# A change to a kernel

A Trainium2 kernel in Tile for eight cores. Each change is traced through the code before it is run; then its result is given, and at the end why.

## The inputs

From the reference program:

~~~python
D_MODEL = 1024
BATCH = 1
SEQ = 2048
DEPTH = 2
CHUNK = 64
N_EVEN = (DEPTH + 1) // 2
N_ODD = DEPTH // 2
A_WIDTH = D_MODEL // 2
A_HEAD_DIM = 128
A_HEADS = A_WIDTH // A_HEAD_DIM
A_SUB = 8
A_NSUB = CHUNK // A_SUB
B_WIDTH = D_MODEL // 2
B_HEAD_DIM = 64
B_HEADS = B_WIDTH // B_HEAD_DIM
B_DECAY_LORA = 64
B_ICL_LORA = 64
B_VRES_LORA = 32
C_WIDTH = D_MODEL
C_BLOCKS = 4
C_BLOCK_DIM = C_WIDTH // C_BLOCKS
C_CONV = 4
C_POW = 8.0
EVEN_SPLITS = (A_WIDTH, 2 * A_WIDTH, 3 * A_WIDTH, 4 * A_WIDTH, 4 * A_WIDTH + B_WIDTH, 4 * A_WIDTH + 2 * B_WIDTH, 4 * A_WIDTH + 3 * B_WIDTH, 4 * A_WIDTH + 4 * B_WIDTH)
EVEN_COLS = 4 * A_WIDTH + 5 * B_WIDTH
ODD_COLS = 2 * C_WIDTH
DEEPNORM_ALPHA = (2.0 * DEPTH) ** 0.25
DEEPNORM_BETA = (8.0 * DEPTH) ** -0.25
LN_EPS = 1e-5
RMS_EPS = 1e-6
B_GN_EPS = B_HEAD_DIM * 1e-5
kernel_name = 'hybrid_hgrn2_rwkv7_rglru_deepnorm_encoder'
_first_inputs = setup_float32
_narrow_inputs = setup_float32
~~~

The reference program's inputs, by name, type and shape, before any split over the cores:

~~~text
x: bfloat16 [1, 2048, 1024]
c: bfloat16 [1, 1024]
ada_w: bfloat16 [2, 1024, 3072]
ada_b: bfloat16 [2, 3072]
ln_g: bfloat16 [2, 1024]
ln_b: bfloat16 [2, 1024]
ev_w_in: bfloat16 [1, 1024, 4608]
ev_w_out: bfloat16 [1, 1024, 1024]
a_lb_logits: bfloat16 [1, 512]
a_norm_g: bfloat16 [1, 512]
b_mu: bfloat16 [1, 5, 512]
b_w0: bfloat16 [1, 512]
b_w1: bfloat16 [1, 512, 64]
b_w2: bfloat16 [1, 64, 512]
b_a0: bfloat16 [1, 512]
b_a1: bfloat16 [1, 512, 64]
b_a2: bfloat16 [1, 64, 512]
b_kk: bfloat16 [1, 512]
b_ka: bfloat16 [1, 512]
b_rk: bfloat16 [1, 8, 64]
b_gn_g: bfloat16 [1, 512]
b_gn_b: bfloat16 [1, 512]
b_vmu: bfloat16 [0, 512]
b_v0: bfloat16 [0, 512]
b_v1: bfloat16 [0, 512, 32]
b_v2: bfloat16 [0, 32, 512]
od_w_in: bfloat16 [1, 1024, 2048]
od_conv_w: bfloat16 [1, 4, 1024]
od_conv_b: bfloat16 [1, 1024]
od_wa: bfloat16 [1, 4, 256, 256]
od_ba: bfloat16 [1, 4, 256]
od_wx: bfloat16 [1, 4, 256, 256]
od_bx: bfloat16 [1, 4, 256]
od_lam: bfloat16 [1, 1024]
od_w_out: bfloat16 [1, 1024, 1024]
~~~

## The kernel

This version passes the check below. Parts that the changes do not touch are left out, as marked.

~~~python
import ml_dtypes
import numpy as np
import concourse.bass as bass
from concourse import mybir
ACT = mybir.ActivationFunctionType
ALU = mybir.AluOpType
AX = mybir.AxisListType
BF = mybir.dt.bfloat16
F32 = mybir.dt.float32
U16 = mybir.dt.uint16
GROUPS = [list(range(8))]
SQRT2 = 2.0 ** 0.5
EXPM05 = float(np.exp(-0.5))
LEVELS_A = (1, 2, 4, 8, 16)
LEVELS_B = (1, 2, 4, 8, 16, 32, 64)
def input_shard_spec():
    ax = ("core_a", "core_b", "hbm")
    r = {"ada_w": (None, None, ax), "ada_b": (None, ax), "b_rk": (None, ax, None), "b_w2": (None, None, ax), "b_a2": (None, None, ax)}
    for nm in ("b_w0", "b_a0", "b_kk", "b_ka", "b_gn_g", "b_gn_b"):
        r[nm] = (None, ax)
    return r
def _constants():
    p = np.arange(128)[:, None]
    f = np.arange(128)[None, :]
    eye = (p == f).astype(np.float32)
    strict = (p < f).astype(np.float32)
    incl = (p <= f).astype(np.float32)
    bd = ((p // 64) == (f // 64)).astype(np.float32)
    bd2 = ((p // 64) == np.arange(2)[None, :]).astype(np.float32)
    eye64 = ((p % 64) == np.arange(64)[None, :]).astype(np.float32)
    c16 = np.concatenate([eye, strict, incl, strict, incl, bd, bd2, eye64], 1)
    ma = []
    s, t = p % 32, np.arange(32)[None, :]
    ma.append(s == t)
    for m in LEVELS_A:
        ma.append(((s // m) % 2 == 0) & (t // m == s // m + 1))
    mb, mbt = [], []
    for m in LEVELS_B:
        up = ((p // m) % 2 == 0) & (f // m == p // m + 1)
        mb.append(up)
        pass
    cu = np.concatenate(ma + mb, 1).astype(np.uint16)
    cf = np.concatenate([eye, np.tile((np.arange(8) % 2)[None, :], (128, 1))], 1).astype(np.float32)
    return c16.astype(ml_dtypes.bfloat16), cu, cf
def kernel(tc, ins, outs):
    nc = tc.nc
    V, S, G, T = nc.vector, nc.scalar, nc.gpsimd, nc.tensor
    pid = nc.partition_id()
    head = pid // 2
    par = pid % 2
    c16n, cun, cfn = _constants()
    def tt(out, a, b, op=ALU.mult, e=None):
        (e or V).tensor_tensor(out=out, in0=a, in1=b, op=op)
    def ts(out, a, s1, s2=None, op0=ALU.mult, op1=ALU.add, e=None):
        if s2 is None:
            (e or V).tensor_scalar(out=out, in0=a, scalar1=s1, scalar2=None, op0=op0)
        else:
            (e or V).tensor_scalar(out=out, in0=a, scalar1=s1, scalar2=s2, op0=op0, op1=op1)
    def stt(out, a, s, b, op0=ALU.mult, op1=ALU.add):
        V.scalar_tensor_tensor(out=out, in0=a, scalar=s, in1=b, op0=op0, op1=op1)
    def act(out, a, f, bias=None, scale=None):
        kw = {}
        if bias is not None:
            kw["bias"] = bias
        if scale is not None:
            kw["scale"] = scale
        S.activation(out=out, in_=a, func=f, **kw)
    from contextlib import ExitStack
    with ExitStack() as es:
        sp = es.enter_context(tc.sbuf_pool(name="sp", bufs=1))
        CLS = [(2064, 13), (4224, 10), (8192, 4), (16384, 4)]
        CLSA = [(2048, 8), (4608, 2)]
        SHARED = ("GT", "hp", "wl", "gAt0", "gAt1", "yc", "yn", "CAH", "cxa", "tr", "sin")
        class Pool:
            def __init__(self, cls, pre):
                self.cls, self.pre = cls, pre
            def tile(self, shape, dt, name=None, tag=None):
                n = 4 if dt == F32 else 2
                for d in shape[1:]:
                    n *= d
                if name in SHARED:
                    flat = sp.tile([128, 512], BF, name=name, tag="c1024", bufs=6)
                    v = flat[0:shape[0], 0:n // 2]
                    v = v.bitcast(dt) if dt != BF else v
                    nm = "abcdef"[:len(shape) - 1]
                    return v.rearrange("p (" + " ".join(nm) + ") -> p " + " ".join(nm), **{a: d for a, d in zip(nm, shape[1:])}) if len(shape) > 2 else v
                if n <= 1024:
                    return sp.tile(list(shape), dt, name=name, **({"tag": tag} if tag else {}))
                for sz, bufs in self.cls:
                    if n <= sz:
                        flat = sp.tile([128, sz // 2], BF, name=name, tag=f"{self.pre}{sz}", bufs=bufs)
                        v = flat[0:shape[0], 0:n // 2]
                        if dt != BF:
                            v = v.bitcast(dt)
                        if len(shape) > 2:
                            nm = "abcdef"[:len(shape) - 1]
                            v = v.rearrange("p (" + " ".join(nm) + ") -> p " + " ".join(nm), **{a: d for a, d in zip(nm, shape[1:])})
                        return v
                raise ValueError((name, n))
        cp = sb = Pool(CLS, "c")
        ap_ = Pool(CLSA, "a")
        pz = es.enter_context(tc.psum_pool(name="pz", bufs=6))
        pa = es.enter_context(tc.psum_pool(name="pa", bufs=2))
        def sml(dt=F32, shape=(128, 512)):
            return pz.tile(list(shape), dt, name="sml", tag="sml")
        def smlA(dt=F32, shape=(128, 512)):
            return pa.tile(list(shape), dt, name="smlA", tag="smlA")
        def big(shape=(128, 512), f=None):
            return [(f or sml)(shape=shape) for _ in range(2)]
        def sa_(shape, dt=BF, name="t"):
            return ap_.tile(list(shape), dt, name=name)
        def st(shape, dt=BF, name="t"):
            return sb.tile(list(shape), dt, name=name)
        ld_ = nc.sync.dma_start
        la_ = nc.scalar.dma_start
        cT = cp.tile([128, 8], BF, name="cT")
        SM1 = cp.tile([14, 128], BF, name="SM1")
        cI = cp.tile([128, 128], BF, name="cI")
        ada = cp.tile([128, 2, 8, 384], BF, name="ada")
        xo = cp.tile([128, 2, 1024], BF, name="xo")
        VR = cp.tile([8, 2, 64], BF, name="VR")
        xs = ins["x"][0].rearrange("(c r p) d -> p c r d", p=128, c=2)
        adw = [ins["ada_w"][l].rearrange("(k p) n -> p k n", p=128) for l in range(2)]
        ld_(out=cT[:], in_=ins["c"][0].rearrange("(k p) -> p k", p=128))
        for h in range(2):
            la_(out=ada[:, 0, 4 * h:4 * h + 4], in_=adw[0][:, 4 * h:4 * h + 4])
        ld_(out=cI[:], in_=nc.inline_tensor(np.ascontiguousarray(c16n[:, 0:128]), name="cid")[:])
        ld_(out=SM1[0:6, :], in_=ins["ada_b"].rearrange("l (g p) -> (l g) p", p=128))
        ld_(out=SM1[6:14, :], in_=ins["b_mu"][0][3:5].rearrange("q (m p) -> (q m) p", p=128))
        ld_(out=VR[0:3], in_=ins["b_mu"][0][0:3, bass.ds(pid * 64, 64)].unsqueeze(1).broadcast_to([3, 2, 64]))
        for i, nm in enumerate(("b_w0", "b_a0", "b_kk", "b_ka")):
            ld_(out=VR[3 + i:4 + i], in_=ins[nm][:, :].unsqueeze(1).broadcast_to([1, 2, 64]))
        ld_(out=VR[7:8], in_=ins["b_rk"][0].unsqueeze(1).broadcast_to([1, 2, 64]))
        for c in range(2):
            la_(out=xo[:, c, :], in_=xs[:, c, bass.ds(pid, 1), :].rearrange("p r d -> p (r d)"))
        wB = cp.tile([128, 8, 4, 64], BF, name="wB")
        wl = cp.tile([128, 4, 2, 64], BF, name="wl")
        wz = cp.tile([128, 8, 512], BF, name="wz")
        lo2 = cp.tile([128, 64], BF, name="lo2")
        c16 = cp.tile([128, c16n.shape[1] - 128], BF, name="c16")
        cf = cp.tile([128, cfn.shape[1]], F32, name="cf")
        cu = cp.tile([128, cun.shape[1]], U16, name="cu")
        ev = ins["ev_w_in"][0].rearrange("(k p) n -> p k n", p=128)
        evB = [ev[:, :, o:o + 512] for o in (2048, 2560, 3072, 4096)]
        evA = ev[:, :, 0:2048].rearrange("p k (q n) -> p k q n", q=4)
        def loads_after_mod0(mo):
            V.tensor_copy(out=wB[0:1, 0, 0, 0:1], in_=mo[0:1, 0:1])
            with tc.manual_schedule(engines={mybir.EngineType.SP}):
                for q in range(3):
                    ld_(out=wB[:, :, q, :], in_=evB[q][:, :, bass.ds(pid * 64, 64)])
        ident = cI[:]
        mask4 = c16[:, 0:512].rearrange("p (a b) -> p a b", a=4)
        bdones = c16[:, 512:640]
        bd2 = c16[:, 640:642]
        eye64 = c16[:, 642:706]
        mA = [cu[:, 32 * i:32 * i + 32] for i in range(6)]
        mB = [cu[:, 192 + 128 * i:192 + 128 * i + 128] for i in range(7)]
        identf = cf[:, 0:128]
        epsc = cp.tile([128, 3], F32, name="epsc")
        G.memset(epsc[:, 0:1], 64e-5)
        G.memset(epsc[:, 1:2], 1e-6)
        G.memset(epsc[:, 2:3], 0.5e-5)
        psm = sml(BF, (128, 16))
        T.transpose(psm[:, 0:14], SM1[:], ident[0:14, 0:14])
        sm1 = cp.tile([128, 14], BF, name="sm1")
        V.tensor_copy(out=sm1[:], in_=psm[:, 0:14])
        adab = sm1[:, 0:6].rearrange("p (l g) -> p l g", l=2)
        muz = sm1[:, 6:14].rearrange("p (q m) -> p q m", q=2)
        cth = cp.tile([128, 8], F32, name="cth")
        cond = cp.tile([128, 8], BF, name="cond")
        act(cth[:], cT[:], ACT.Tanh, scale=0.5)
        stt(cth[:], cth[:], 1.0, cT[:], op0=ALU.add, op1=ALU.mult)
        ts(cond[:], cth[:], 0.5)
        mods = [None, None]
        def modulation(l):
            pm = sml(shape=(128, 4))
            for i in range(3):
                for k in range(8):
                    T.matmul(pm[:, i:i + 1], lhsT=ada[:, l, k, 128 * i:128 * i + 128], rhs=cond[:, k:k + 1], start=(k == 0), stop=(k == 7))
            mo = cp.tile([128, 4], F32, name=f"mo{l}")
            V.memset(mo[:, 3:4], 0.0)
            tt(mo[:, 0:3], pm[:, 0:3], adab[:, l, :], ALU.add)
            if l == 0:
                loads_after_mod0(mo)
            me = cp.tile([128, 8, 4], F32, name=f"me{l}")
            with tc.collective(replica_groups=GROUPS, shared_outs=[me[:]], sems=1) as cc:
                inc = cc.remote_dma_broadcast_einops(me[:], mo[:], remote_sem=cc.sems[0], repeat="R p f -> S p R f")
                cc.wait_inc(cc.sems[0], inc, acquire=[me[:]])
            md = cp.tile([128, 24], F32, name=f"md{l}")
            V.tensor_copy(out=md[:].rearrange("p (r i) -> p r i", i=3), in_=me[:, :, 0:3])
            ts(md[:, 8:24], md[:, 8:24], 1.0, op0=ALU.add)
            mods[l] = md
            return md
        md = modulation(0)
        hTo = cp.tile([128, 8, 2, 128], BF, name="hTo")
        pxs = []
        for h in range(2):
            px = sml(BF, (128, 4, 2, 128))
            for kk in range(4):
                for c in range(2):
                    T.transpose(px[:, kk, c, :], xo[:, c, 128 * (4 * h + kk):128 * (4 * h + kk) + 128], ident)
            for kk in range(4):
                k = 4 * h + kk
                if kk % 2:
                    act(hTo[:, k], px[:, kk], ACT.Identity, scale=md[:, 8 + k:9 + k], bias=md[:, k:k + 1])
                else:
                    ts(hTo[:, k], px[:, kk], md[:, 8 + k:9 + k], md[:, k:k + 1])
        HH = [cp.tile([128, 2, 8, 2, 2, 128], BF, name=f"H{q}") for q in range(2)]
        H = [HH[q // 2][:, q % 2] for q in range(4)]
        with tc.collective(replica_groups=GROUPS, shared_outs=[h[:] for h in H], sems=4) as cc:
            for q in range(4):
                inc = cc.remote_dma_broadcast_einops(
                    H[q][:].rearrange("p r k c t -> p r (k c t)"), hTo[:, 2 * q:2 * q + 2].rearrange("p k c t -> p (k c t)"),
                    remote_sem=cc.sems[q], repeat="R p f -> S p R f")
                cc.wait_inc(cc.sems[q], inc, acquire=[H[q][:]])
        wA = cp.tile([128, 8, 4, 128], BF, name="wA")
        gnb = cp.tile([128, 2, 64], BF, name="gnb")
        ang = cp.tile([128, 128], BF, name="ang")
        SM2 = cp.tile([80, 128], BF, name="SM2")
        wo = [cp.tile([128, 8, 1024], BF, name="wo0"), None]
        lnr = cp.tile([128, 2, 2, 1024], BF, name="lnr")
        V.tensor_copy(out=wB[0:1, 0, 3, 0:1], in_=hTo[0:1, 7, 0, 0:1])
        with tc.manual_schedule(engines={mybir.EngineType.SP}):
            ld_(out=wB[:, :, 3, :], in_=evB[3][:, :, bass.ds(pid * 64, 64)])
            ld_(out=wl[:, :, 0, :], in_=ins["b_w1"][0].rearrange("(m p) n -> p m n", p=128))
            ld_(out=wl[:, :, 1, :], in_=ins["b_a1"][0].rearrange("(m p) n -> p m n", p=128))
# ... lines 227 to 242 left out
        U = []
        def bproj(grp):
            P = [big() for _ in grp]
            PH = None
# ... lines 247 to 252 left out
            if grp[0] == 0:
                PH = smlA(shape=(128, 4))
# ... lines 255 to 257 left out
            for i, q in enumerate(grp):
                if q < 3:
# ... lines 260 to 264 left out
                    U.append(u)
                else:
                    gth = st([128, 1024], F32, name="gth")
                    for n in range(2):
# ... lines 269 to 272 left out
        wl1 = cp.tile([128, 2, 4, 2, 64], BF, name="wl1")
# ... lines 274 to 276 left out
        PEQ = {mybir.EngineType.PE}
        with tc.manual_schedule(engines=PEQ):
# ... lines 279 to 281 left out
            vf = cp.tile([128, 8], F32, name="vf")
# ... lines 283 to 298 left out
        hall = st([128, 8, 2, 2, 128], name="hall")
        with tc.collective(replica_groups=GROUPS, shared_outs=[hall[:]], sems=1) as cc:
            inc = cc.remote_dma_broadcast_einops(hall[:].rearrange("p r j c t -> p r (j c t)"), hp[:].rearrange("p j c t -> p (j c t)"),
                                                 remote_sem=cc.sems[0], repeat="R p f -> S p R f")
            cc.wait_inc(cc.sems[0], inc, acquire=[hall[:]])
        V.tensor_copy(out=wo[0][0:1, 0, 0:1], in_=hp[0:1, 0, 0, 0:1])
        with tc.manual_schedule(engines={mybir.EngineType.SP}):
            ld_(out=wo[0][:], in_=ins["ev_w_out"][0].rearrange("(k p) n -> p k n", p=128))
            for l in range(2):
                for i, nm in enumerate(("ln_g", "ln_b")):
                    ld_(out=lnr[:, l, i, :], in_=ins[nm][l].unsqueeze(0).broadcast_to([128, 1024]))
        om = cp.tile([128, 3], F32, name="om")
# ... lines 311 to 319 left out
        nkk = cp.tile([128, 1], F32, name="nkk")
# ... lines 321 to 338 left out
        cvf = cp.tile([128, 10, 8], F32, name="cvf")
        V.tensor_copy(out=cvf[:].rearrange("p a b -> p (a b)"), in_=psc[:])
        hb = cp.tile([128, 2, 8], F32, name="hb")
        ts(hb[:], cvf[:, 5:7, :], 0.5)
        sp4 = cp.tile([128, 8], F32, name="sp4")
        sa = cp.tile([128, 8], F32, name="sa")
        nsp4 = cp.tile([128, 8], F32, name="nsp4")
# ... lines 346 to 352 left out
        ts(sp4[:], sp4[:], 4.0)
        with tc.manual_schedule(engines=PEQ):
            qh = sa_([128, 8, 128], name="qh")
            q0 = sa_([128, 8, 128], name="q0")
# ... lines 357 to 361 left out
            for n in range(2):
                sl = slice(512 * n, 512 * n + 512)
                for qi in range(2):
# ... lines 365 to 368 left out
                    if qi:
                        act(fA[:, sl], pp[:], ACT.Tanh, scale=0.5)
                    else:
                        act(q0f[:, sl], pp[:], ACT.Copy)
            ts(khf, fA[:], -0.5, 0.5)
# ... lines 374 to 384 left out
        half = cp.tile([128, 4], F32, name="half")
# ... lines 386 to 399 left out
        with tc.manual_schedule(engines=PEQ):
            iA = sa_([128, 8, 128], name="iA")
            gA = sa_([128, 8, 128], name="gA")
            for rh in range(4):
# ... lines 404 to 408 left out
                gAt = sb.tile([128, 2, 128], F32, name=f"gAt{rh % 2}", tag=f"gAt{rh % 2}")
# ... lines 410 to 415 left out
        rst = cp.tile([128, 8, 128], BF, name="rst")
# ... lines 417 to 421 left out
        cm = cp.tile([128, 8], F32, name="cm")
        V.tensor_copy(out=cm[:], in_=Bc[:, :, 63])
        gs_ = cp.tile([128, 8], F32, name="gs_")
# ... lines 425 to 432 left out
        ec0 = cp.tile([128, 1], F32, name="ec0")
        act(ec0[:], cm[:, 0:1], ACT.Exp)
        ecn = cp.tile([128, 8], F32, name="ecn")
# ... lines 436 to 442 left out
        AR = st([128, 8, 2, 128], name="AR")
        Bt = st([128, 8, 128], name="Bt")
        Kt = st([128, 8, 128], name="Kt")
        def jt(t):
            return t[:].rearrange("p (j t) -> p j t", j=8)
# ... lines 448 to 455 left out
        VG = st([128, 8, 2, 2, 64], name="VG")
# ... lines 457 to 463 left out
        RW = st([128, 2, 8, 2, 64], name="RW")
        TBK = st([128, 8, 2, 2, 64], name="TBK")
# ... lines 466 to 477 left out
        bs = cp.tile([128, 8, 2], F32, name="bs")
        V.tensor_copy(out=bs[:], in_=pbn[:])
        SC = st([128, 2, 8, 4, 128], name="SC")
        SCf = SC[:].rearrange("p c j q t -> p (c j) q t")
        strict, incl = mask4[:, 0:1, :].broadcast_to([128, 4, 128]), mask4[:, 1:2, :].broadcast_to([128, 4, 128])
        def score(ty):
            for g in range(4):
                gl = slice(4 * g, 4 * g + 4)
                ps = sml(shape=(128, 4, 128))
                for i in range(4):
                    j, pr = 4 * (g % 2) + i, slice(64 * (g // 2), 64 * (g // 2) + 64)
                    T.matmul(ps[:, i, :], lhsT=(Bt, Kt)[ty // 2][pr, j, :], rhs=AR[pr, j, ty % 2, :], start=True, stop=True)
                if ty % 2:
                    act(SCf[:, gl, ty, :], ps[:], ACT.Copy)
                    tt(SCf[:, gl, ty, :], SCf[:, gl, ty, :], incl, e=G)
                else:
                    tt(SCf[:, gl, ty, :], ps[:], strict)
        score(0)
        Y = st([128, 16, 128], name="Y")
        X = st([128, 16, 128], name="X")
        Q = st([128, 16, 128], name="Q")
# ... lines 499 to 501 left out
        for g in range(4):
            gl = slice(4 * g, 4 * g + 4)
            V.copy_predicated(out=Y[:, gl], mask=mB[0].unsqueeze(1).broadcast_to([128, 4, 128]), data=SCf[:, gl, 0, :])
            px = sml(BF, (128, 4, 128))
            for i in range(4):
                T.transpose(px[:, i, :], Y[:, 4 * g + i, :], ident)
            act(X[:, gl], px[:], ACT.Copy)
        def after_level(lv):
            if lv == 1:
                score(2)
            if lv == 2:
                mv_()
            if lv == 3:
                score(1)
            if lv == 4:
                score(3)
        def mv_():
            for c in range(2):
                pv = sml(shape=(128, 8, 64))
                for j in range(8):
                    T.matmul(pv[:, j, :], lhsT=SC[:, c, j, 2, :], rhs=VG[:, j, 0, c, :], start=True, stop=True)
                act(RW[:, c, :, 1, :], pv[:], ACT.Copy)
# ... lines 524 to 526 left out
        def gnw(i):
            return gnb[:, i, :].unsqueeze(1).unsqueeze(1).broadcast_to([128, 2, 8, 64])
        def gn_prep():
            tt(P1[:], gnw(0), gv, e=G)
            tt(P2[:], VG[:, :, 0].rearrange("p j c n -> p c j n"), bs[:].rearrange("p j c -> p c j").unsqueeze(3).broadcast_to([128, 2, 8, 64]), e=G)
            tt(P2[:], P2[:], gnw(1), ALU.add, e=G)
            tt(P2[:], P2[:], gv, e=G)
        def halves(t, m, odd):
            return t.rearrange("p (b two m) -> p b two m", two=2, m=m)[:, :, odd, :]
        def halves4(t, m, odd):
            return t.rearrange("p g (b two m) -> p g b two m", two=2, m=m)[:, :, :, odd, :]
        for lv in range(1, 7):
# ... lines 539 to 545 left out
            for g in range(4):
                gl = slice(4 * g, 4 * g + 4)
                py = sml(shape=(128, 4, 64 // m, m))
                for i in range(4):
                    T.matmul(py[:, i], lhsT=Q[:, 4 * g + i, :], rhs=halves(Y[:, 4 * g + i, :], m, 1), start=True, stop=True)
                V.copy_predicated(out=halves4(Y[:, gl], m, 1), mask=halves(mB[lv], m, 1).unsqueeze(1).broadcast_to([128, 4, 64 // m, m]), data=py[:])
            if lv < 6:
                m2 = 2 * m
                for g in range(4):
# ... lines 555 to 558 left out
                    if g % 2:
                        V.tensor_copy(out=halves4(X[:, gl], m2, 0), in_=px[:])
                    else:
                        act(halves4(X[:, gl], m2, 0), px[:], ACT.Copy)
            after_level(lv)
# ... lines 564 to 573 left out
        WZ = st([128, 16, 2, 64], name="WZ")
# ... lines 575 to 580 left out
        GT = st([128, 8, 64], name="GT")
        GH = st([128, 8, 64], F32, name="GH")
# ... lines 583 to 604 left out
        SBb = cp.tile([128, 8, 2, 64], BF, name="SBb")
        SBa = cp.tile([128, 8, 128], BF, name="SBa")
        for c in range(2):
            py = sml(shape=(128, 8, 64))
            pr = slice(64 * c, 64 * c + 64)
            for j in range(8):
# ... lines 611 to 617 left out
                if j < 7:
                    stt(Sall[pr, j + 1, :], pst[pr, :], gs_[pr, j:j + 1], GH[pr, j, :])
                else:
                    stt(T0[:], pst[pr, :], gs_[pr, j:j + 1], GH[pr, j, :])
                    psh = sml(shape=(128, 64))
# ... lines 623 to 626 left out
            s1 = cp.tile([128, 8], F32, name=f"s1{c}")
            s2 = cp.tile([128, 8], F32, name=f"s2{c}")
            m2 = cp.tile([128, 8], F32, name=f"m2{c}")
# ... lines 630 to 636 left out
            yc = sb.tile([128, 8, 64], BF, name="yc", tag="yc")
            yn = sb.tile([128, 8, 64], BF, name="yn", tag="yn")
            def bc(t):
                return t[:].unsqueeze(2).broadcast_to([128, 8, 64])
# ... lines 641 to 646 left out
        PT = sa_([128, 8, 128], name="PT")
        G.memset(PT[:], 0.0)
        def dscore(kk_, qq_, mask):
            pd = smlA(shape=(128, 8, 32))
            for r in range(8):
                for b in range(4):
                    T.matmul(pd[32 * b:32 * b + 32, r, :], lhsT=kk_[:, r, 32 * b:32 * b + 32], rhs=qq_[:, r, 32 * b:32 * b + 32], start=True, stop=True)
            V.copy_predicated(out=DGb[:], mask=mask.unsqueeze(1).broadcast_to([128, 8, 32]), data=pd[:])
        dscore(khA, q0, mA[0])
        D = fA[:]
        poff = None
        for li, m in enumerate((1, 2, 4, 8, 16, 32, 64)):
            nb = 1024 // (2 * m)
            if m <= 16:
                dscore(khA, qh, mA[li + 1])
            else:
                if poff is None:
                    poff = big((128, 4, 128), smlA)
# ... lines 665 to 673 left out
            Dn = ap_.tile([128, nb], F32, name=f"Dn{m}")
            tt(Dn[:], Dv[:, :, 0], Dv[:, :, 1])
            D = Dn[:]
# ... lines 677 to 684 left out
        KT = sa_([128, 8, 128], name="KT")
# ... lines 686 to 692 left out
        SL = sa_([128, 9, 128], F32, name="SL")
        G.memset(SL[:, 0, :], 0.0)
        cD = cp.tile([128, 9], F32, name="cD")
        flag = cp.tile([128, 1], F32, name="flag")
        V.tensor_copy(out=flag[:], in_=cf[:, bass.ds(pid + 128, 1)])
        V.tensor_copy(out=cD[:, 0:1], in_=flag[:])
        for r in range(8):
# ... lines 700 to 703 left out
        sall = sa_([128, 8, 128], name="sall")
        with tc.collective(replica_groups=GROUPS, shared_outs=[sall[:]], sems=1) as cc:
            inc = cc.remote_dma_broadcast_einops(sall[:], sfin[:], remote_sem=cc.sems[0], repeat="R p f -> S p R f")
            cc.wait_inc(cc.sems[0], inc, acquire=[sall[:]])
        sin = sa_([128, 128], F32, name="sin")
        V.tensor_copy(out=sin[:], in_=sall[:, bass.ds(head * 2, 1), :].rearrange("p r n -> p (r n)"))
# ... lines 710 to 719 left out
        os_ = cp.tile([128, 8], F32, name="os_")
# ... lines 721 to 723 left out
        on = sa_([128, 8, 128], name="on")
# ... lines 725 to 728 left out
        DW = st([128, 8, 4, 128], name="DW")
# ... lines 730 to 734 left out
        for i in range(2):
            w = cp.tile([128, 8, 1024], BF, name=f"w1{i}")
            nc.sync.dma_start(out=w[:], in_=ins["od_w_in"][0].rearrange("(k p) n -> p k n", p=128)[:, :, 1024 * i:1024 * i + 1024])
            w1.append(w)
        wo[1] = cp.tile([128, 8, 1024], BF, name="wo1")
        nc.sync.dma_start(out=wo[1][:], in_=ins["od_w_out"][0].rearrange("(k p) n -> p k n", p=128))
        wg = cp.tile([128, 2, 8, 256], BF, name="wg")
        for i, nm in enumerate(("od_wa", "od_wx")):
            nc.sync.dma_start(out=wg[:, i], in_=ins[nm][0].rearrange("g (m p) n -> p (g m) n", p=128))
        for l in range(1, 2):
            gb = big(f=smlA)
# ... lines 746 to 752 left out
        RCa = cp.tile([128, 8, 128], BF, name="RCa")
        RCb = cp.tile([128, 2, 8, 64], BF, name="RCb")
        with tc.collective(replica_groups=GROUPS, shared_outs=[RCa[:]], sems=1) as cc:
            inc = cc.remote_dma_broadcast_einops(RCa[:], SBa[:], remote_sem=cc.sems[0], rearrange="R p S f -> S p R f")
            cc.wait_inc(cc.sems[0], inc, acquire=[RCa[:]])
        with tc.collective(replica_groups=GROUPS, shared_outs=[RCb[:]], sems=1) as cc:
            inc = cc.remote_dma_broadcast_einops(RCb[:], SBb[:], remote_sem=cc.sems[0], rearrange="R p S c f -> S p c R f")
            cc.wait_inc(cc.sems[0], inc, acquire=[RCb[:]])
        def outproj(mix, xin, l, korder, each=None):
            py = [big() for _ in range(2)]
            for c in range(2):
                for n in range(2):
                    T.matmul(py[c][n][:], lhsT=ident, rhs=xin[:, c, 512 * n:512 * n + 512], start=True, stop=False)
            for k in korder:
                if each is not None:
                    each(k)
                for c in range(2):
                    for n in range(2):
                        T.matmul(py[c][n][:], lhsT=mix(k, c), rhs=wo[l][:, k, 512 * n:512 * n + 512], start=False, stop=(k == korder[-1]))
            return py
        def lnorm(py, l, xn, done=None):
            st6 = sb.tile([128, 2, 2, 6], F32, name="st6", tag="st6")
            mv = sb.tile([128, 2, 3], F32, name="mv", tag="mv")
            for c in range(2):
                for n in range(2):
                    V.bn_stats(out=st6[:, c, n, :], in_=py[c][n][:])
                V.bn_aggr(out=mv[:, c, 0:2], in_=st6[:, c].rearrange("p a b -> p (a b)"))
                act(mv[:, c, 1:2], mv[:, c, 1:2], ACT.Ln, bias=epsc[:, 2:3])
                act(mv[:, c, 1:2], mv[:, c, 1:2], ACT.Exp, scale=-0.5)
                stt(mv[:, c, 2:3], mv[:, c, 0:1], -1.0, mv[:, c, 1:2], op0=ALU.mult, op1=ALU.mult)
                act(xn[:, c, 0:512], py[c][0][:], ACT.Identity, scale=mv[:, c, 1:2], bias=mv[:, c, 2:3])
                ts(xn[:, c, 512:1024], py[c][1][:], mv[:, c, 0:1], mv[:, c, 1:2], op0=ALU.subtract, op1=ALU.mult)
                if done is not None:
                    done(c)
        mixT = st([128, 8, 2, 128], name="mixT")
        for kh_ in range(2):
            pt = sml(BF, (128, 4, 2, 128))
            for kk in range(4):
                for c in range(2):
                    if kh_ == 0:
                        src = RCa[:, 2 * kk + c, :]
                        T.transpose(pt[:, kk, c, :], src, ident)
                    else:
                        src = RCb[:, c, 2 * kk:2 * kk + 2, :].rearrange("p r f -> p (r f)")
                        T.transpose(pt[:, kk, c, :], src, ident)
            V.tensor_copy(out=mixT[:, 4 * kh_:4 * kh_ + 4, 0], in_=pt[:, :, 0])
            act(mixT[:, 4 * kh_:4 * kh_ + 4, 1], pt[:, :, 1], ACT.Copy)
        xn0 = st([128, 2, 1024], name="xn0")
        S.preload_act_table_set("natural_log_exp_and_others")
        lnorm(outproj(lambda k, c: mixT[:, k, c, :], xo, 0, range(8)), 0, xn0)
        a1 = cp.tile([128, 2, 8], F32, name="a1")
        tt(a1[:, 0, :], cv[:, 8, :], mods[1][:, 8:16])
        tt(a1[:, 1, :], cv[:, 9, :], mods[1][:, 8:16])
        tt(a1[:, 1, :], a1[:, 1, :], mods[1][:, 0:8], ALU.add)
        h1 = st([128, 8, 2, 131], name="h1")
        for kh_ in range(2):
            pt = sml(BF, (128, 4, 2, 128))
            for kk in range(4):
                for c in range(2):
                    T.transpose(pt[:, kk, c, :], xn0[:, c, 128 * (4 * kh_ + kk):128 * (4 * kh_ + kk) + 128], ident)
            for kk in range(4):
                k = 4 * kh_ + kk
                if kk % 2:
                    act(h1[:, k, :, 3:131], pt[:, kk], ACT.Identity, scale=a1[:, 0, k:k + 1], bias=a1[:, 1, k:k + 1])
                else:
                    ts(h1[:, k, :, 3:131], pt[:, kk], a1[:, 0, k:k + 1], a1[:, 1, k:k + 1])
        tail = st([128, 8, 2, 3], name="tail")
        V.tensor_copy(out=tail[:], in_=h1[:, :, :, 128:131])
        tr = st([128, 8, 48], name="tr")
        with tc.collective(replica_groups=GROUPS, shared_outs=[tr[:]], sems=1) as cc:
            inc = cc.remote_dma_broadcast_einops(tr[:], tail[:].rearrange("p m c f -> p (m c f)"), remote_sem=cc.sems[0], repeat="R p f -> S p R f")
            cc.wait_inc(cc.sems[0], inc, acquire=[tr[:]])
        HL = st([128, 17, 8, 3], name="HL")
        G.memset(HL[:, 0], 0.0)
        trv = tr[:].rearrange("p r (m c f) -> p r m c f", m=8, c=2)
        for c in range(2):
            V.tensor_copy(out=HL[:, 1 + 8 * c:9 + 8 * c], in_=trv[:, :, :, c, :])
        for c in range(2):
            V.tensor_copy(out=h1[:, :, c, 0:3], in_=HL[:, bass.ds(pid + 8 * c, 1)].rearrange("p r m f -> p (r m) f"))
        x1 = st([128, 2, 1024], name="x1")
        tt(x1[:], xn0[:], lnr[:, 0, 0, :].unsqueeze(1).broadcast_to([128, 2, 1024]), e=G)
        tt(x1[:], x1[:], lnr[:, 0, 1, :].unsqueeze(1).broadcast_to([128, 2, 1024]), ALU.add, e=G)
        XC = st([128, 8, 2, 132], name="XC")
        xcb = st([128, 8, 256], name="xcb")
        g1t = st([128, 8, 256], name="g1t")
        sg = st([128, 8, 256], name="sg")
        thg = st([128, 2, 8, 256], F32, name="thg")
        avT = st([128, 2, 8, 256], F32, name="avT")
        av, Tt = avT[:, 0], avT[:, 1]
        hs = st([128, 8, 256], F32, name="hs")
        a2 = hs
        gx = st([128, 8, 256], name="gx")
        ssum = cp.tile([128, 8, 2], F32, name="ssum")
        def proj(m0):
            pt = sml(shape=(128, 2, 256))
            for mm in range(2):
                m = m0 + mm
                for k in range(8):
                    T.matmul(pt[:, mm, :], lhsT=w1[m // 8][:, k, 128 * (m % 8):128 * (m % 8) + 128], rhs=h1[:, k, :, 3:131], start=(k == 0), stop=(k == 7))
            return pt
        def xproj(g):
            pt = proj(2 * g)
            act(XC[:, 2 * g:2 * g + 2, :, 3:131], pt[:].rearrange("p m (c t) -> p m c t", c=2), ACT.Copy)
        def halo():
            ph = smlA(shape=(128, 8, 2, 3))
            for m in range(8):
                for k in range(8):
                    T.matmul(ph[:, m], lhsT=w1[0][:, k, 128 * m:128 * m + 128], rhs=h1[:, k, :, 0:3], start=(k == 0), stop=(k == 7))
            V.tensor_copy(out=XC[:, :, :, 0:3], in_=ph[:])
        def gates(g):
            gl = slice(2 * g, 2 * g + 2)
            pc = sml(shape=(128, 2, 2, 128))
            for m_ in range(2):
                m = 2 * g + m_
                for kk in range(4):
                    T.matmul(pc[:, m_], lhsT=DW[:, m, kk, :], rhs=XC[:, m, :, kk:kk + 128], start=(kk == 0), stop=(kk == 3))
            for m_ in range(2):
                m = 2 * g + m_
                ts(xcb[:, m, :], pc[:, m_].rearrange("p c t -> p (c t)"), cvf[:, 4, m:m + 1], op0=ALU.add)
            for i in range(2):
                pgt = (sml, smlA)[i](shape=(128, 2, 256))
                for mo in range(2):
                    for mi in range(2):
                        T.matmul(pgt[:, mo, :], lhsT=wg[:, i, 2 * g + mi, 128 * mo:128 * mo + 128], rhs=xcb[:, 2 * g + mi, :], start=(mi == 0), stop=(mi == 1))
                for mo in range(2):
                    m = 2 * g + mo
                    act(thg[:, i, m, :], pgt[:, mo, :], ACT.Tanh, scale=0.5, bias=hb[:, i, m:m + 1])
                    if i == 0:
                        act(av[:, m, :], thg[:, 0, m, :], ACT.Exp, scale=nsp4[:, m:m + 1], bias=nsp4[:, m:m + 1])
                        act(Tt[:, m, :], thg[:, 0, m, :], ACT.Tanh, scale=sp4[:, m:m + 1], bias=sp4[:, m:m + 1])
            tt(a2[:, gl], av[:, gl], av[:, gl], e=G)
            V.tensor_reduce(out=ssum[:, gl], in_=thg[:, 0, gl].rearrange("p m (c t) -> p m c t", c=2), axis=AX.X, op=ALU.add)
            stt(Tt[:, gl], a2[:, gl], 1.0, Tt[:, gl], op0=ALU.add, op1=ALU.mult)
            stt(gx[:, gl], thg[:, 1, gl], 1.0, xcb[:, gl], op0=ALU.add, op1=ALU.mult)
        def gproj(g):
            pt = proj(8 + 2 * g)
            ml = slice(2 * g, 2 * g + 2)
            act(g1t[:, ml], pt[:], ACT.Tanh, scale=0.5)
            stt(sg[:, ml], g1t[:, ml], 1.0, pt[:], op0=ALU.add, op1=ALU.mult)
        with tc.manual_schedule(engines=PEQ):
            xproj(0)
            xproj(1)
            xproj(2)
            halo()
            gates(0)
            xproj(3)
            gates(1)
            gproj(0)
            gates(2)
            gproj(1)
            gates(3)
            gproj(2)
            gproj(3)
        a4 = av.rearrange("p m (c t) -> p m c t", c=2)
        u4 = Tt.rearrange("p m (c t) -> p m c t", c=2)
        as_ = cp.tile([128, 8, 2], F32, name="as_")
        V.tensor_copy(out=as_[:], in_=a4[:, :, :, 0])
        V.memset(a4[:, :, :, 0], 0.0)
        h4 = hs[:].rearrange("p m (c t) -> p m c t", c=2)
        def scan(g):
            gl = slice(2 * g, 2 * g + 2)
            V.tensor_tensor_scan(out=hs[:, gl].rearrange("p m t -> p (m t)"), data0=av[:, gl].rearrange("p m t -> p (m t)"),
                                 data1=Tt[:, gl].rearrange("p m t -> p (m t)"), initial=0.0, op0=ALU.mult, op1=ALU.add)
        for h in range(2):
            hl = slice(4 * h, 4 * h + 4)
            act(Tt[:, hl], Tt[:, hl], ACT.Sqrt, scale=0.25)
            for g in (2 * h, 2 * h + 1):
                gl = slice(2 * g, 2 * g + 2)
                tt(Tt[:, gl], Tt[:, gl], gx[:, gl])
                scan(g)
        cxo = cp.tile([128, 8, 2, 2], F32, name="cxo")
        ts(ssum[:], ssum[:], 128.0, op0=ALU.add)
        tt(ssum[:], ssum[:], nsp4[:].unsqueeze(2).broadcast_to([128, 8, 2]))
        act(cxo[:, :, :, 0], ssum[:], ACT.Exp)
        V.tensor_copy(out=cxo[:, :, :, 1], in_=h4[:, :, :, 127])
        cxa = cp.tile([128, 8, 32], F32, name="cxa")
        with tc.collective(replica_groups=GROUPS, shared_outs=[cxa[:]], sems=1) as cc:
            inc = cc.remote_dma_broadcast_einops(cxa[:], cxo[:].rearrange("p m c q -> p (m c q)"), remote_sem=cc.sems[0], repeat="R p f -> S p R f")
            cc.wait_inc(cc.sems[0], inc, acquire=[cxa[:]])
        cxv = cxa[:].rearrange("p r (m c q) -> p q m c r", m=8, c=2)
        CAH = cp.tile([128, 2, 8, 2, 8], F32, name="CAH")
        for q in range(2):
            for c in range(2):
                V.tensor_copy(out=CAH[:, q, :, c, :], in_=cxv[:, q, :, c, :])
        V.memset(CAH[:, 0, :, 0, 0:1], 0.0)
        PHs = cp.tile([128, 8, 17], F32, name="PHs")
        V.memset(PHs[:, :, 0:1], 0.0)
        PHo = cp.tile([128, 8, 16], F32, name="PHo")
        V.tensor_tensor_scan(out=PHo[:].rearrange("p m s -> p (m s)"), data0=CAH[:, 0].rearrange("p m c r -> p (m c r)"),
                             data1=CAH[:, 1].rearrange("p m c r -> p (m c r)"), initial=0.0, op0=ALU.mult, op1=ALU.add)
        V.tensor_copy(out=PHs[:, :, 1:17], in_=PHo[:])
        hin = cp.tile([128, 8, 2], F32, name="hin")
        for c in range(2):
            V.tensor_copy(out=hin[:, :, c:c + 1], in_=PHs[:, :, bass.ds(pid + 8 * c, 1)])
        tt(hin[:], hin[:], as_[:])
        tt(u4[:, :, :, 0], u4[:, :, :, 0], hin[:], ALU.add)
        mix1 = st([128, 8, 2, 128], name="mix1")
        def gated(k):
            if k % 2 == 0:
                g, gl = k // 2, slice(k, k + 2)
                scan(g)
                tt(mix1[:, gl].rearrange("p m c t -> p m (c t)"), hs[:, gl], sg[:, gl])
        xn1 = st([128, 2, 1024], name="xn1")
        S.preload_act_table_set("natural_log_exp_and_others")
        py1 = outproj(lambda k, c: mix1[:, k, c, :], x1, 1, range(8), gated)
        OA = [cp.tile([128, 8, 1024], BF, name=f"OA{c}") for c in range(2)]
        od = outs[0][0].rearrange("(c r p) d -> p c r d", c=2, p=128)
        def done(c):
            tt(xn1[:, c, :], xn1[:, c, :], lnr[:, 1, 0, :])
            tt(xn1[:, c, :], xn1[:, c, :], lnr[:, 1, 1, :], ALU.add)
        lnorm(py1, 1, xn1, done)
        for c in range(2):
            with tc.collective(replica_groups=GROUPS, shared_outs=[OA[c][:]], sems=1) as cc:
                inc = cc.remote_dma_broadcast_einops(OA[c][:], xn1[:, c, :], remote_sem=cc.sems[0], repeat="R p f -> S p R f")
                cc.wait_inc(cc.sems[0], inc, acquire=[OA[c][:]])
            for hh in range(2):
                nc.sync.dma_start(out=od[:, c, 4 * hh:4 * hh + 4, :], in_=OA[c][:, 4 * hh:4 * hh + 4, :])
~~~

## The check

Each version is built for the chip and then run in the instruction-level simulator with its race detector on. The run must end, and the outputs must be finite and agree with the reference within bounds. A version can fail by a data race, a semaphore race, a deadlock, NaN or inf, wrong values, a read of memory that it has not written, or a refusal by the build. The simulator fills memory that was never written with NaN and refuses most reads of bytes that still belong to an earlier tile. Tile gives a tile its slot at its first write; tiles of one tag take their slots in the order in which the code first writes them, while other ready work may be reordered; a deadlock over slots is found when the kernel is built.

## Change 1, to the kernel above

~~~diff
--- before.py
+++ after.py
@@ -2,6 +2,8 @@
 import numpy as np
 import concourse.bass as bass
 from concourse import mybir
+from concourse.libnrt import PhysicalAddress, get_dma_mask_from_physical
+from concourse.replica_groups import logical_to_physical_core_id
 ACT = mybir.ActivationFunctionType
 ALU = mybir.AluOpType
 AX = mybir.AxisListType
@@ -955,15 +957,27 @@
         xn1 = st([128, 2, 1024], name="xn1")
         S.preload_act_table_set("natural_log_exp_and_others")
         py1 = outproj(lambda k, c: mix1[:, k, c, :], x1, 1, range(8), gated)
-        OA = [cp.tile([128, 8, 1024], BF, name=f"OA{c}") for c in range(2)]
+        OA = [cp.tile([128, 7, 1024], BF, name=f"OA{c}") for c in range(2)]
         od = outs[0][0].rearrange("(c r p) d -> p c r d", c=2, p=128)
         def done(c):
             tt(xn1[:, c, :], xn1[:, c, :], lnr[:, 1, 0, :])
             tt(xn1[:, c, :], xn1[:, c, :], lnr[:, 1, 1, :], ALU.add)
         lnorm(py1, 1, xn1, done)
+        with tc.collective(replica_groups=GROUPS, shared_outs=[OA[0][:], OA[1][:]], sems=2) as cc:
+            for arm in tc.SwitchCoreId([mybir.EngineType.Pool]):
+                rank = arm.logical % 8
+                phys = [logical_to_physical_core_id(arm.logical - rank + r, arm.node_id_4) for r in range(8)]
+                if rank == 0:
+                    cc.wait_entry_barrier(synchronizes=[OA[0][:], OA[1][:]])
+                    for c in range(2):
+                        need = sum(bin(get_dma_mask_from_physical(phys[r], phys[0])).count("1") for r in range(1, 8))
+                        cc.wait_inc(cc.sems[c], need, acquire=[OA[c][:]])
+                else:
+                    to = PhysicalAddress.from_phys(phys[0], node_id=arm.node_id_4)
+                    mask = get_dma_mask_from_physical(phys[rank], phys[0])
+                    for c in range(2):
+                        cc.remote_dma(OA[c][:, rank - 1, :], xn1[:, c, :], remote_sem=cc.sems[c], pid=to.pnc, routing_id=to.rid, dma_engine_mask=mask)
         for c in range(2):
-            with tc.collective(replica_groups=GROUPS, shared_outs=[OA[c][:]], sems=1) as cc:
-                inc = cc.remote_dma_broadcast_einops(OA[c][:], xn1[:, c, :], remote_sem=cc.sems[0], repeat="R p f -> S p R f")
-                cc.wait_inc(cc.sems[0], inc, acquire=[OA[c][:]])
-            for hh in range(2):
-                nc.sync.dma_start(out=od[:, c, 4 * hh:4 * hh + 4, :], in_=OA[c][:, 4 * hh:4 * hh + 4, :])
+            nc.sync.dma_start(out=od[:, c, 0, :], in_=xn1[:, c, :])
+            for h0, h1_ in ((0, 4), (4, 7)):
+                nc.sync.dma_start(out=od[:, c, 1 + h0:1 + h1_, :], in_=OA[c][:, h0:h1_, :])
~~~

### Trace

1. Hunks.
 - Imports: two helper modules, no memory touched.
 - `OA`: shape goes from `[128, 8, 1024]` to `[128, 7, 1024]` BF, for c = 0 and 1.
 - Exchange: two collectives of one semaphore, each with a broadcast and a wait, become one collective with `sems=2`. It holds a per-core switch on Pool: rank 0 takes the entry barrier and two waits, ranks 1 to 7 issue two `cc.remote_dma` each.
 - Stores: `od[:, c, 0, :]` now comes from `xn1`, and `od[:, c, 1:5]` and `od[:, c, 5:8]` come from `OA[c][:, 0:4]` and `OA[c][:, 4:7]`.

2. Tile size and slot. One `OA` needs 7 * 1024 * 2 = 14336 bytes. That exceeds 8192, so `for sz, bufs in self.cls` selects `(16384, 4)`, as 16384 bytes did before. The view is `flat[0:128, 0:7168]`, rearranged with a = 7 and b = 1024. The tag and slot count are unchanged, so there is no space growth.

3. Earlier owners of that tag. The late printed tiles in it are `w10`, `w11`, `wo1` (8 * 1024 * 2 = 16384), `thg` and `avT` (2 * 8 * 256 * 4 = 16384), then `OA0` and `OA1`. With four slots, each `OA` lands on bytes that an earlier tile used on every core. The memory is recycled, not fresh. The last reads of `w11` (gproj) and `thg` (gates) precede `outproj`, while `wo1` is read until the last matmul of `py1`. Could the allocation cycle? The sends depend on `xn1`, which needs `py1` and `lnorm`; neither reads `OA`. Two of the older owners retire without any `OA` write, so no cycle follows.

4. Shapes of the send. On rank 1, `OA[c][:, rank - 1, :]` is index 0; on rank 4, index 3; on rank 7, index 6, the last valid one. Each destination is [128, 1024] BF, and `xn1[:, c, :]` is [128, 1024] BF from `st([128, 2, 1024])`. The shapes agree, and the seven destinations on rank 0 are disjoint.

5. Row mapping on rank 0. `od` is arranged `p c r d`, and row r belongs to core r, since the input side loads `xs[:, c, bass.ds(pid, 1), :]`. Rank 0 stores its own `xn1` to r = 0. The range (0, 4) stores slots 0..3 to r = 1..4, and (4, 7) stores slots 4..6 to r = 5..7. Slot s came from rank s + 1, so each row is right and all eight are covered for both c.

6. Semaphores on rank 0. `cc.sems[0]` receives only the c = 0 sends and `cc.sems[1]` only the c = 1 sends. The wait totals the popcount of the mask from each of ranks 1 to 7, and each sender passes the same function's mask for the same pair: `get_dma_mask_from_physical(phys[rank], phys[0])`. Does each engine in the mask contribute exactly one? The Trainium skill's DMA page says that each participating engine's last descriptor adds one strongly ordered increment after that engine's data. That fits the formula for the remote semaphore, although the exact helper contract is not printed. A full count requires every sender, so a partial mixture of senders cannot meet the wait early. Within this collective no other traffic uses these two semaphores.

7. Entry order. Could rank 3 write rank 0's recycled slot while rank 0 still reads the old tile? Rank 0 has `cc.wait_entry_barrier(synchronizes=[OA[0][:], OA[1][:]])`; the sender arms have no such line. The old broadcasts carried no explicit barrier either, only `remote_dma_broadcast_einops`, so the sending call must be what takes the peers' ready signals in that form. Whether `cc.remote_dma` does likewise is builder behaviour that is not printed. This stays a possible race, not an established one.

8. Sources of the sends. `done(c)` writes `xn1[:, c, :]` with two Vector operations before the collective in program order, and Tile tracks that read. Nothing rewrites `xn1` afterwards; the added store from `xn1` only reads it. No conflict.

9. Rank 0's stores. They read `OA[c]` after `cc.wait_inc(..., acquire=[OA[c][:]])` on Pool, and the SP stores depend on that acquire through the tile history. Each arm issues on Pool, where a DMA is legal: bf16 to bf16, SBUF on both sides, no PSUM operand.

10. The same code on rank 5. Its arm executes only the `else` branch, which writes slot 4 of rank 0's `OA`. Who writes rank 5's own `OA`? Every `cc.remote_dma` targets `to = PhysicalAddress.from_phys(phys[0], ...)`, so nothing arrives on rank 5, and no local line writes `OA`. The removed broadcast had `repeat="R p f -> S p R f"`, which filled every receiver, and the removed wait had guarded it on every core.

11. Are the reads also inside the switch? The final loop `for c in range(2):` is outside the `with` and outside the arms. Rank 5 therefore executes `in_=OA[c][:, h0:h1_, :]` for (0, 4) and (4, 7) and both c: four stores reading 7 * 1024 elements per partition and per c, none of which any instruction delivered there. It also stores its own row block into r = 0 of its output.

12. What do those bytes hold? By step 3 the slot was recycled from weights, `thg` or `avT`, so on ranks 1 to 7 it still carries the earlier tile's bytes. `shared_outs` declares `OA` as an output of the collective and can satisfy the build's dependency tracking, but it moves no data on those cores. The simulator refuses most reads of bytes that still belong to an earlier tile. If the declaration alone transferred ownership, the store would carry stale or NaN data into that core's output instead.

13. Could the non-zero cores' outputs be irrelevant? The unconditional stores suggest a design in which only core 0's result is wanted, and rank 0's path in steps 4 to 9 is consistent. Output selection is not printed. Even then, the unwritten read itself occurs during execution on seven cores. The omitted lines, `bproj` included, precede this and do not bear on it.

14. Weighing. Rank 0 closes on shape, mapping and count. The missing sender-side barrier is only possible and rests on unseen call behaviour. The read of `OA` on ranks 1 to 7 happens on every schedule and has no writer there, so it ranks first. The likely failure is a refused read of another tile's bytes, with wrong or NaN outputs on those cores as the next form. The main route to a pass is a check that takes only core 0's output and a collective that marks `OA` as owned.

Verdict before the run: it reads memory that it has not written, or goes out of bounds (chance of passing: 38 in 100).

### Result

The version read memory that it had not written, or went out of bounds.

~~~text
concourse.bass_interp.WorkerFailure: Worker process crashed during simulation: 3 (exit code 1), 4 (exit code 1), 6 (exit code 1), 7 (exit code 1), 8 (exit code 1)
Worker 3 raised RuntimeError: Attempt to read data for sbuf tensor OA0_2708 (id: 181) accessed memory that's potentially conflicting with
- w11_2092 (line 93, id: 147)
(The other workers' errors are in this exception's `raised`, and on stderr.)
~~~

## Trying a fix

Steps 10 to 12 found this fault: the message's `OA0` slot still belongs to `w11`, one of the `[128, 8, 1024]` weights, because every send targets core 0. The unconditional stores must sit where their data arrives. `od[:, c, 0, :]` has the same slip: elsewhere row 0 is not `xn1`'s row.

~~~diff
--- before.py
+++ after.py
@@ -978,6 +978,9 @@
                     for c in range(2):
                         cc.remote_dma(OA[c][:, rank - 1, :], xn1[:, c, :], remote_sem=cc.sems[c], pid=to.pnc, routing_id=to.rid, dma_engine_mask=mask)
-        for c in range(2):
-            nc.sync.dma_start(out=od[:, c, 0, :], in_=xn1[:, c, :])
-            for h0, h1_ in ((0, 4), (4, 7)):
-                nc.sync.dma_start(out=od[:, c, 1 + h0:1 + h1_, :], in_=OA[c][:, h0:h1_, :])
+        for arm in tc.SwitchCoreId([mybir.EngineType.SP]):
+            rank = arm.logical % 8
+            for c in range(2):
+                nc.sync.dma_start(out=od[:, c, rank, :], in_=xn1[:, c, :])
+                if rank == 0:
+                    for h0, h1_ in ((0, 4), (4, 7)):
+                        nc.sync.dma_start(out=od[:, c, 1 + h0:1 + h1_, :], in_=OA[c][:, h0:h1_, :])
~~~

Only rank 0 now reads `OA`, after the join and behind the full announced count; each other core stores its own row from `xn1`, so no unwritten slot is read. The main risks are a check that compares all eight cores' outputs, which the gather to core 0 cannot serve, a refusal of a switch on SP, and a hidden ordering fault in the sends. The first weighs most, yet a pass is somewhat likelier than not. Chance of passing: 64 in 100.

The patched version passed the check.

The run confirms that `OA` may be read on rank 0 alone, and that the check accepts seven outputs holding only their own row; the patched version was not run on a chip. The patch cures the fault and keeps the gather. It gives up the SP stores outside a switch. Storing to `rank` in place of row 0 was not tested alone, so the run does not prove that it was needed.

## Why change 1 failed

The rule is in the message and in the stated check: most reads of bytes that still belong to an earlier tile are refused, and these stores' reads are. `shared_outs` and `acquire=` move no data, and the arms of ranks 1 to 7 do not even hold a wait.

Before the change, the broadcast with `repeat="R p f -> S p R f"` filled `OA[c]` on all eight cores, so the same stores had a writer everywhere.

On a chip the same stores would copy an earlier tile's bytes into rows 1 to 7 of seven cores' outputs; that follows from the code, not run.

The trace in hindsight. Steps 10 to 12 decided it. Step 9 is false where it says the stores come "after `cc.wait_inc(..., acquire=[OA[c][:]])` on Pool": by default that call executes nothing on Pool, and the stores, as later reads of `OA`, wait for the count themselves. Step 12's alternative, that the declaration might transfer ownership, is settled by the refusal. Step 7's doubt, the missing barrier line in the sender arms, rested on builder behaviour; the patched version keeps those lines, and its simulator pass does not settle the chip. Step 13 was right on both counts: the check accepts a result that is complete on core 0 alone, yet the read fails during the run, which closes step 14's route to a pass.

To carry over. When a broadcast to all cores becomes a gather to one, check that every later read of the receive buffer runs only on a core where something still writes those bytes, because elsewhere a recycled slot keeps an earlier tile's bytes.
